# Rescheduling the attention/SGU mixer across Pool, Scalar, Vector and Tensor engines, with smaller moves in the norm and PLE steps

A Trainium2 kernel in raw Bass, reviewed for correctness before it was run.

## The reference

~~~python
import math
import jax, jax.numpy as jnp
from jax import lax
import numpy as np
D_MODEL = 1024
BATCH = 1
SEQ = 512
DEPTH = 2
ATT_HEADS = 8
ATT_KV_HEADS = 2
HEAD_DIM = 64
WINDOW = 128
ROT_DIM = HEAD_DIM // 4
ROPE_THETA = 500000.0
SGU_GROUPS = 8
SGU_GROUP_DIM = 64
CHUNK = 128
CONV_WIDTH = 3
CONV_DIM = D_MODEL
D_FF = 2816
PLE_DIM = 256
N_EVEN = (DEPTH + 1) // 2
N_ODD = DEPTH // 2
ALPHA = (2 * DEPTH) ** 0.25
BETA = (8 * DEPTH) ** -0.25
LN_EPS = 1e-5
Q_W = ATT_HEADS * HEAD_DIM
KV_W = ATT_KV_HEADS * HEAD_DIM
SGU_W = SGU_GROUPS * SGU_GROUP_DIM
AB_IN = Q_W + 2 * KV_W + 2 * SGU_W
AB_OUT = Q_W + SGU_W
kernel_name = "hybrid_gmlp_swa_shortconv_deepnorm"
def layer_norm(x, g, b):
    xf = x.astype(jnp.float32)
    mu = jnp.mean(xf, axis=-1, keepdims=True)
    var = jnp.mean(jnp.square(xf - mu), axis=-1, keepdims=True)
    y = (xf - mu) * lax.rsqrt(var + LN_EPS)
    return (y * g.astype(jnp.float32) + b.astype(jnp.float32)).astype(x.dtype)
def swiglu(x, w_gate, w_up, w_down):
    return (jax.nn.silu(x @ w_gate) * (x @ w_up)) @ w_down
def partial_rotary(x, positions):
    half = ROT_DIM // 2
    inv = jnp.power(ROPE_THETA, -jnp.arange(half, dtype=jnp.float32) * (2.0 / ROT_DIM))
    ang = positions.astype(jnp.float32)[..., None] * inv
    cos = jnp.cos(ang)[:, :, None, :]
    sin = jnp.sin(ang)[:, :, None, :]
    xf = x.astype(jnp.float32)
    x1 = xf[..., :half]
    x2 = xf[..., half:ROT_DIM]
    rot = jnp.concatenate([x1 * cos - x2 * sin, x2 * cos + x1 * sin, xf[..., ROT_DIM:]], axis=-1)
    return rot.astype(x.dtype)
def sliding_window_sink_attention(q, k, v, sinks):
    b, s = q.shape[0], q.shape[1]
    nb = s // WINDOW
    g = ATT_HEADS // ATT_KV_HEADS
    qb = q.reshape(b, nb, WINDOW, ATT_KV_HEADS, g, HEAD_DIM)
    def band(t):
        tb = t.reshape(b, nb, WINDOW, ATT_KV_HEADS, HEAD_DIM)
        prev = jnp.pad(tb, ((0, 0), (1, 0), (0, 0), (0, 0), (0, 0)))[:, :-1]
        return jnp.concatenate([prev, tb], axis=2)
    kb, vb = band(k), band(v)
    scores = jnp.einsum('bnqhgd,bnkhd->bnhgqk', qb, kb).astype(jnp.float32) * (HEAD_DIM ** -0.5)
    qi = jnp.arange(WINDOW)[:, None]
    kj = jnp.arange(2 * WINDOW)[None, :]
    diff = qi + WINDOW - kj
    blk = jnp.arange(nb)[:, None, None]
    valid = (diff >= 0) & (diff < WINDOW) & (blk * WINDOW + kj - WINDOW >= 0)
    scores = jnp.where(valid[None, :, None, None], scores, -1e30)
    sink = jnp.broadcast_to(sinks.astype(jnp.float32).reshape(1, 1, ATT_KV_HEADS, g, 1, 1),
                            scores.shape[:-1] + (1,))
    probs = jax.nn.softmax(jnp.concatenate([scores, sink], axis=-1), axis=-1)[..., :-1]
    out = jnp.einsum('bnhgqk,bnkhd->bnqhgd', probs.astype(vb.dtype), vb)
    return out.reshape(b, s, ATT_HEADS * HEAD_DIM)
def chunked_sgu(u, v, ln_g, ln_b, w_s, b_s):
    b, s = u.shape[0], u.shape[1]
    nc = s // CHUNK
    u = jax.nn.gelu(u)
    v = layer_norm(jax.nn.gelu(v), ln_g, ln_b)
    vc = v.reshape(b, nc, CHUNK, SGU_GROUPS, SGU_GROUP_DIM)
    w = w_s * jnp.tril(jnp.ones((CHUNK, CHUNK), dtype=w_s.dtype))
    mixed = jnp.einsum('gts,bcsgd->bctgd', w, vc) + jnp.transpose(b_s)[None, None, :, :, None]
    return u * mixed.reshape(b, s, SGU_W)
def short_conv_mixer(x, w_in, conv_w, w_out):
    s = x.shape[1]
    gate_b, gate_c, z = jnp.split(x @ w_in, 3, axis=-1)
    zp = jnp.pad(gate_c * z, ((0, 0), (CONV_WIDTH - 1, 0), (0, 0)))
    y = conv_w[0] * zp[:, 0:s]
    for t in range(1, CONV_WIDTH):
        y = y + conv_w[t] * zp[:, t:t + s]
    return (gate_b * y) @ w_out
def setup_inputs(seed: int = 0) -> dict:
    key = jax.random.key(seed)
    ks = jax.random.split(key, 24)
    nrm = jax.random.normal
    f32 = jnp.float32
    x = nrm(ks[0], (BATCH, SEQ, D_MODEL), f32)
    p = nrm(ks[1], (DEPTH, BATCH, SEQ, PLE_DIM), f32)
    offset = jax.random.randint(ks[2], (BATCH, 1), 0, 4096, dtype=jnp.int32)
    positions = offset + jnp.arange(SEQ, dtype=jnp.int32)[None, :]
    ln_g = 1.0 + 0.02 * nrm(ks[3], (DEPTH, 3, D_MODEL), f32)
    ln_b = 0.02 * nrm(ks[4], (DEPTH, 3, D_MODEL), f32)
    ffn_w_gate = nrm(ks[5], (DEPTH, 2, D_MODEL, D_FF), f32) * D_MODEL ** -0.5
    ffn_w_up = nrm(ks[6], (DEPTH, 2, D_MODEL, D_FF), f32) * D_MODEL ** -0.5
    ffn_w_down = nrm(ks[7], (DEPTH, 2, D_FF, D_MODEL), f32) * (D_FF ** -0.5 * BETA)
    ab_w_in = nrm(ks[8], (N_EVEN, D_MODEL, AB_IN), f32) * D_MODEL ** -0.5
    ab_sinks = nrm(ks[9], (N_EVEN, ATT_HEADS), f32)
    sgu_ln_g = 1.0 + 0.02 * nrm(ks[10], (N_EVEN, SGU_W), f32)
    sgu_ln_b = 0.02 * nrm(ks[11], (N_EVEN, SGU_W), f32)
    sgu_w_s = nrm(ks[12], (N_EVEN, SGU_GROUPS, CHUNK, CHUNK), f32) * CHUNK ** -0.5
    sgu_b_s = 1.0 + 0.1 * nrm(ks[13], (N_EVEN, SGU_GROUPS, CHUNK), f32)
    ab_w_out = nrm(ks[14], (N_EVEN, AB_OUT, D_MODEL), f32) * (AB_OUT ** -0.5 * BETA)
    sc_w_in = nrm(ks[15], (N_ODD, D_MODEL, 3 * CONV_DIM), f32) * D_MODEL ** -0.5
    sc_conv_w = nrm(ks[16], (N_ODD, CONV_WIDTH, CONV_DIM), f32) * CONV_WIDTH ** -0.5
    sc_w_out = nrm(ks[17], (N_ODD, CONV_DIM, D_MODEL), f32) * (CONV_DIM ** -0.5 * BETA)
    ple_w_proj = nrm(ks[18], (DEPTH, PLE_DIM, D_MODEL), f32) * PLE_DIM ** -0.5
    ple_w_gate = nrm(ks[19], (DEPTH, D_MODEL, D_MODEL), f32) * D_MODEL ** -0.5
    return {"x": x, "p": p, "positions": positions, "ln_g": ln_g, "ln_b": ln_b,
            "ffn_w_gate": ffn_w_gate, "ffn_w_up": ffn_w_up, "ffn_w_down": ffn_w_down,
            "ab_w_in": ab_w_in, "ab_sinks": ab_sinks, "sgu_ln_g": sgu_ln_g, "sgu_ln_b": sgu_ln_b,
            "sgu_w_s": sgu_w_s, "sgu_b_s": sgu_b_s, "ab_w_out": ab_w_out,
            "sc_w_in": sc_w_in, "sc_conv_w": sc_conv_w, "sc_w_out": sc_w_out,
            "ple_w_proj": ple_w_proj, "ple_w_gate": ple_w_gate}
def reference(x, p, positions, ln_g, ln_b, ffn_w_gate, ffn_w_up, ffn_w_down,
              ab_w_in, ab_sinks, sgu_ln_g, sgu_ln_b, sgu_w_s, sgu_b_s, ab_w_out,
              sc_w_in, sc_conv_w, sc_w_out, ple_w_proj, ple_w_gate):
    b, s = x.shape[0], x.shape[1]
    g = ATT_HEADS // ATT_KV_HEADS
    splits = [Q_W, Q_W + KV_W, Q_W + 2 * KV_W, Q_W + 2 * KV_W + SGU_W]
    for i in range(DEPTH):
        ff1 = swiglu(x, ffn_w_gate[i, 0], ffn_w_up[i, 0], ffn_w_down[i, 0])
        x = layer_norm(ALPHA * x + 0.5 * ff1, ln_g[i, 0], ln_b[i, 0])
        j = i // 2
        if i % 2 == 0:
            h = x @ ab_w_in[j]
            q, k, v, su, sv = jnp.split(h, splits, axis=-1)
            q = partial_rotary(q.reshape(b, s, ATT_HEADS, HEAD_DIM), positions)
            q = q.reshape(b, s, ATT_KV_HEADS, g, HEAD_DIM)
            k = partial_rotary(k.reshape(b, s, ATT_KV_HEADS, HEAD_DIM), positions)
            v = v.reshape(b, s, ATT_KV_HEADS, HEAD_DIM)
            att = sliding_window_sink_attention(q, k, v, ab_sinks[j])
            sgu = chunked_sgu(su, sv, sgu_ln_g[j], sgu_ln_b[j], sgu_w_s[j], sgu_b_s[j])
            mix = jnp.concatenate([att, sgu], axis=-1) @ ab_w_out[j]
        else:
            mix = short_conv_mixer(x, sc_w_in[j], sc_conv_w[j], sc_w_out[j])
        x = layer_norm(ALPHA * x + mix, ln_g[i, 1], ln_b[i, 1])
        ff2 = swiglu(x, ffn_w_gate[i, 1], ffn_w_up[i, 1], ffn_w_down[i, 1])
        x = layer_norm(ALPHA * x + 0.5 * ff2, ln_g[i, 2], ln_b[i, 2])
        x = x + (p[i] @ ple_w_proj[i]) * jax.nn.sigmoid(x @ ple_w_gate[i])
    return x
_drawn_inputs = setup_inputs
def setup_inputs(seed=0):
    import zlib
    import numpy as np
    out = dict(_drawn_inputs(seed))
    spreads = {}
    factors = {'ab_sinks': 8.0, 'sgu_ln_g': 8.0, 'sgu_ln_b': 8.0, 'sgu_b_s': 3.789}
    for name, (base, spread) in spreads.items():
        noise = np.random.default_rng([zlib.crc32(name.encode()), seed]).standard_normal(out[name].shape)
        drawn = base * np.exp(spread * noise) if base else spread * noise
        out[name] = __import__('jax').numpy.asarray(drawn.astype(out[name].dtype))
    for name, factor in factors.items():
        out[name] = (out[name] * factor).astype(out[name].dtype)
    return out
~~~

## The kernel before

This version passed the check below.

Parts that the change does not touch are left out, as marked.

~~~python
from contextlib import ExitStack
import concourse.bass as bass
import numpy as np
from concourse import mybir
F32 = mybir.dt.float32
F32R = mybir.dt.float32r
I32 = mybir.dt.int32
ALU = mybir.AluOpType
ACT = mybir.ActivationFunctionType
AX = mybir.AxisListType
P = 128
T = 512
TH = T // 2
D = 1024
DT = D // P
DEPTH = 2
D_FF = 2816
FT = D_FF // P
FT_GROUPS = (8, 8, 6)
PLE_T = 256 // P
RING = 4
SLAB = 8 * P
HEADS, KV_HEADS, HEAD_DIM = 8, 2, 64
QT = HEADS * HEAD_DIM // P
BLOCKS = T // P
UNITS = BLOCKS * QT
STEPS = UNITS // 2 + 2
ROT_HALF = 8
ROPE_THETA = 500000.0
ALPHA = (2 * DEPTH) ** 0.25
LN_EPS = 1e-5
MASKED = 1e30
MAGIC = 1.5 * 2.0 ** 23
TWO_PI = 2 * np.pi
HEAD = 3
X_CHUNKS = ((0, 1), (1, 2), (2, 4), (4, 8))
PIECES = ((0, 2), (2, 4), (4, 8))
# ... lines 38 to 63 left out
def build_program(nc, xT, pT, positions, ln_gb, w_up, w_down8, w_down6, w_mix0, w_mix1, w_ple,
                  sinks, sgu_gb, sgu_wT, sgu_b, conv_w, consts, outT):
    FIRST, AUX_ONLY, N_SLABS = plan_slabs()
# ... lines 67 to 69 left out
    with ctx:
        def sb(name, shape, dt=F32):
            return ctx.enter_context(nc.sbuf_tensor(name, shape, dt))
        def sem(name):
            return ctx.enter_context(nc.semaphore(name))
# ... lines 75 to 125 left out
        bank = [ctx.enter_context(nc.psum_tensor(f"bank{b}", [P, T], F32)) for b in range(8)]
# ... lines 127 to 141 left out
        mean2_ready = sem("mean2_ready")
        first_product, second_read, second_square = (
            sem("first_product"), sem("second_read"), sem("second_square"))
        first_normed, first_xf, first_hi, first_lo = (
            sem("first_normed"), sem("first_xf"), sem("first_hi"), sem("first_lo"))
        var_ready, std_ready, diag_ready = sem("var_ready"), sem("std_ready"), sem("diag_ready")
        spread_ready, normed_ready, xf_ready = sem("spread_ready"), sem("normed_ready"), sem("xf_ready")
        ple_done, ple_read, mixed_in = sem("ple_done"), sem("ple_read"), sem("mixed_in")
        angle_ready, table_ready = sem("angle_ready"), sem("table_ready")
        rot_done, rot_ready = sem("rot_done"), sem("rot_ready")
        v_turned, vz_ready = sem("v_turned"), sem("vz_ready")
        scores_done, scores_read, max_ready, exp_ready = (
            sem("scores_done"), sem("scores_read"), sem("max_ready"), sem("exp_ready"))
        probs_ready, turned, probsT_ready, pv_done = (
            sem("probs_ready"), sem("turned"), sem("probsT_ready"), sem("pv_done"))
        gelu_v, v_var, v_std, v_scaled, v_normed = (
            sem("gelu_v"), sem("v_var"), sem("v_std"), sem("v_scaled"), sem("v_normed"))
        gelu_u, spatial_done, spatial_read, sgu_ready = (
            sem("gelu_u"), sem("spatial_done"), sem("spatial_read"), sem("sgu_ready"))
# ... lines 161 to 173 left out
        X_OF = {"load": 0, (0, 0): 1, (0, 1): 2, (0, 2): 3, "ple": 4, (1, 0): 5, (1, 1): 6, (1, 2): 7}
        NORM_OF = {X_OF[layer, which]: 3 * layer + which for layer in range(DEPTH) for which in range(3)}
        WHOLE, FIRST_HALF, SECOND_HALF = None, 0, 1
        CHAIN = [5 * (norm // 3) + 2 * (norm % 3) for norm in range(3 * DEPTH)]
# ... lines 178 to 243 left out
        def _(pool):
# ... lines 245 to 249 left out
            def split_x(refresh, d, hi, lo, part=WHOLE):
                pool.wait_ge(x_hi_ready, DT * refresh + d + 1)
                if refresh == 0:
                    for c, (d0, _) in enumerate(X_CHUNKS):
                        if d == d0:
                            pool.wait_ge(x_loaded[c], 16)
                elif refresh != X_OF["ple"]:
                    pool.wait_ge(xf_ready, DT * NORM_OF[refresh] + d + 1)
                nc.gpsimd.tensor_tensor(tile_part(lo, d, part), tile_part(xf, d, part),
                                        tile_part(hi, d, part).bitcast(F32), ALU.subtract).then_inc(x_lo_ready, 1)
            for d in range(DT):
                split_x(0, d, a_hi, a_lo)
            nc.gpsimd.memset(kz, 0.0).then_inc(const_ready, 1)
            nc.gpsimd.memset(vz, 0.0).then_inc(const_ready, 1)
            nc.gpsimd.memset(mask, 0.0).then_inc(pool_chain, 1)
            pool.wait_ge(pool_chain, 1)
            nc.gpsimd.affine_select(out=mask[:, 0:P], in_=mask[:, 0:P], compare_op=ALU.is_gt, fill=MASKED,
                                    base=0, pattern=[[1, P]], channel_multiplier=-1).then_inc(const_ready, 1)
            nc.gpsimd.affine_select(out=mask[:, P:2 * P], in_=mask[:, P:2 * P], compare_op=ALU.is_ge,
                                    fill=MASKED, base=0, pattern=[[-1, P]],
                                    channel_multiplier=1).then_inc(const_ready, 1)
            pool.wait_ge(const_loaded, 16 * 8)
            spatial3 = spatial.rearrange("p (g t) -> p g t", g=8)
            nc.gpsimd.affine_select(out=spatial3, in_=spatial3, compare_op=ALU.is_ge, fill=0.0, base=0,
                                    pattern=[[0, 8], [1, P]], channel_multiplier=-1).then_inc(const_ready, 1)
            def norm_part(layer, which, hi, lo):
                if which < 2:
                    for d in range(DT):
                        done = DT * halved(layer, which) + d + 1
                        pool.wait_ge(first_hi, done)
                        pool.wait_ge(first_xf, done)
                        nc.gpsimd.tensor_tensor(tile_part(lo, d, FIRST_HALF), tile_part(xf, d, FIRST_HALF),
                                                tile_part(hi, d, FIRST_HALF).bitcast(F32),
                                                ALU.subtract).then_inc(first_lo, 1)
                for d in range(DT):
                    split_x(X_OF[layer, which], d, hi, lo, WHOLE if which == 2 else SECOND_HALF)
            def mixer_part():
                for tb in range(BLOCKS):
                    v = tile(v_act, tb)
                    pool.wait_ge(v_scaled, tb + 1)
                    nc.gpsimd.tensor_tensor(v, v, sgu_gain, ALU.mult).then_inc(pool_chain, 1)
                    pool.wait_ge(pool_chain, 2 + tb)
                    nc.gpsimd.tensor_tensor(v, v, sgu_bias, ALU.add).then_inc(v_normed, 1)
            for layer in range(DEPTH):
                x_hi, x_lo, o_hi, o_lo = (a_hi, a_lo, b_hi, b_lo) if layer == 0 else (b_hi, b_lo, a_hi, a_lo)
                norm_part(layer, 0, x_hi, x_lo)
                if layer == 0:
# ... lines 297 to 303 left out
        def _(act):
            def split_chunk(c):
                act.wait_ge(x_loaded[c], 16)
                for d in range(*X_CHUNKS[c]):
                    nc.scalar.activation(tile(a_hi, d), tile(xf, d), ACT.Copy).then_inc(x_hi_ready, 1)
            act.wait_ge(const_ready, 2)
            nc.scalar.activation(warm_tile[:, 0:1], mean_col[:, 0:1], ACT.Copy)
            split_chunk(0)
            for c, (k0, k1) in enumerate(PIECES):
                for j in range(HEAD):
                    act.wait_ge(head_loaded[c][j] if c < 2 else loaded[j], 16)
                    nc.scalar.activation(w_hi[:, j, k0 * P:k1 * P], raw[:, j, k0 * P:k1 * P],
                                         ACT.Copy).then_inc(head_hi if c < 2 else hi_ready, 1)
                split_chunk(c + 1)
            act.wait_ge(loaded[HEAD], 16)
            nc.scalar.activation(w_hi[:, HEAD, :], raw[:, HEAD, :], ACT.Copy).then_inc(hi_ready, 1)
            act.dma_start(ident_rot[:, :], consts).then_inc(const_loaded, 16)
            act.dma_start(gb[:, :], ln_gb).then_inc(const_loaded, 16)
# ... lines 322 to 345 left out
            def ffn(layer, half, o_hi):
                for g, ft in enumerate(FT_GROUPS):
# ... lines 348 to 357 left out
                    if layer == 0 and half == 0 and g == 0:
                        act.wait_ge(angle_ready, 1)
                        nc.scalar.activation(sin, temp[:, 0, :], ACT.Sin).then_inc(table_ready, 1)
                        nc.scalar.activation(cos, temp[:, 1, :], ACT.Sin).then_inc(table_ready, 1)
                        warm(ACT.Silu)
                    if half == 1 and g == 0:
                        act.wait_ge(p_loaded, 16 * (layer + 1))
                        nc.scalar.activation(p_hi[:, :], p_raw, ACT.Copy).then_inc(p_hi_ready, 1)
            def final_products(norm, n0, part):
                warm(ACT.Sqrt)
                for d in range(DT):
                    cols = part_of(part if d == DT - 1 else WHOLE)
                    n = n0 + d
                    if d >= 2:
                        act.wait_ge(sums_ready, 12 * norm + 2 * max(1, d - 2))
                    act.wait_ge(bank_read[n % RING], uses(n) + 1)
                    nc.scalar.activation(square[:, d % 2, cols], tile(xf, d)[:, cols],
                                         ACT.Square).then_inc(square_ready, 1)
# ... lines 376 to 382 left out
                                     bias=eps[:, scale:scale + 1]).then_inc(std_ready, 1)
            def gain_and_bias(norm, d, hi, part, signals):
                c, g0 = norm * DT + d, 3 * DEPTH * DT
                for dst, signal in ((tile_part(hi, d, part), signals[0]), (tile_part(xf, d, part), signals[1])):
                    nc.scalar.activation(dst, temp[:, d % 2, part_of(part)], ACT.Identity, scale=gb[:, c:c + 1],
                                         bias=gb[:, g0 + c:g0 + c + 1]).then_inc(signal, 1)
            def normalise(layer, which, scale, hi, next_func, extra):
                norm = 3 * layer + which
                deviation(norm, WHOLE, scale)
                warm(next_func)
                extra(-1)
                for d in range(DT):
                    act.wait_ge(normed_ready, norm * DT + d + 1)
                    gain_and_bias(norm, d, hi, WHOLE, (x_hi_ready, xf_ready))
                    extra(d)
            def normalise_halves(layer, which, scale, hi, next_func, n7):
                norm, hn = 3 * layer + which, halved(layer, which)
                deviation(norm, FIRST_HALF, scale)
                act.wait_ge(slab_done, n7 + 1)
                refill(n7)
                act.wait_ge(second_read, hn + 1)
# ... lines 404 to 414 left out
            def attention_mixer(o_hi):
                m0, h0 = FIRST["mix", 0], H_BEFORE["mix", 0]
                def take(n, dst, func=ACT.Copy):
                    act.wait_ge(slab_done, n + 1)
                    nc.scalar.activation(dst, bank[n % RING][:, :], func).then_inc(bank_read[n % RING], 1)
                def exps(u):
                    lo = P if u < QT else 0
# ... lines 422 to 429 left out
                    act.wait_ge(act_chain, 3 * u + 3)
                    nc.scalar.activation(warm_tile[:, 2:3], mean_col[:, 0:1], ACT.Copy).then_inc(exp_ready, 1)
                def turned_out(u):
                    act.wait_ge(turned, u + 1)
                    if u >= 2:
# ... lines 435 to 437 left out
                    dst = tile(probsT, u % 2).rearrange("p (g k) -> p g k", g=2)[:, :, lo:]
                    nc.scalar.activation(dst, src, ACT.Copy).then_inc(probsT_ready, 1)
                def att_out(n):
                    act.wait_ge(pv_done, QT * (n + 1))
                    dst = o_hi[:, 0:QT * T].rearrange("p (j t) -> p j t", j=QT)[:, :, n * P:(n + 1) * P]
                    src = bank[7][:, :].rearrange("p (j t) -> p j t", j=QT)
                    nc.scalar.activation(dst, src, ACT.Copy).then_inc(h_hi_ready, 1)
                for j in range(QT):
                    take(m0 + j, tile(q, j))
                    refill(m0 + j)
                take(m0 + 4, square[:, 0, :])
                refill(m0 + 4)
                for w in range(STEPS):
                    n = m0 + 5 + w
                    if w == 0:
                        take(n, gate[:, 0, :])
                    if w == 4:
                        act.wait_ge(slab_done, n + 1)
                        for tb in range(BLOCKS):
                            b = (m0 + 6 + tb) % RING
                            nc.scalar.activation(tile(v_act, tb), bank[b][:, :],
                                                 ACT.Gelu_apprx_tanh).then_inc(bank_read[b], 1)
                    if 5 <= w < 9:
                        take(n, tile(u_act, w - 5))
                    if w < 9:
                        act.wait_ge(slab_done, n + 1)
                        refill(n)
                    if w == 0:
                        act.wait_ge(v_turned, 1)
                        act.wait_ge(const_ready, 7)
                        vz4 = vz.rearrange("p (g n c) -> p g n c", g=2, n=BLOCKS)
                        src = bank[6][:, :].rearrange("p (n c) -> p n c", n=BLOCKS)
                        for g in range(2):
                            c = slice(g * HEAD_DIM, (g + 1) * HEAD_DIM)
                            nc.scalar.activation(vz4[:, g, :, c], src[:, :, c], ACT.Copy).then_inc(vz_ready, 1)
                    for u in (2 * w, 2 * w + 1):
                        if 2 <= u < UNITS + 2:
                            turned_out(u - 2)
                        if u < UNITS:
                            exps(u)
                    if w == 6:
                        act.wait_ge(v_var, 1)
                        nc.scalar.activation(sgu_std[:, :], stats2[:, :, 1], ACT.Sqrt,
                                             bias=eps[:, 0:1]).then_inc(v_std, 1)
                    if w >= 3 and w % 2 == 1:
                        att_out((w - 3) // 2)
                    if w == UNITS // 2:
                        for j in range(4):
                            act.wait_ge(bank_read[(m0 + 10 + j) % RING], uses(m0 + 10 + j) + 1)
                            nc.scalar.activation(tile(u_act, j), tile(u_act, j),
                                                 ACT.Gelu_apprx_tanh).then_inc(gelu_u, 1)
                for j in range(4):
                    act.wait_ge(sgu_ready, j + 1)
                    nc.scalar.activation(tile(o_hi, QT + j), inner[:, j % 2, :], ACT.Copy).then_inc(h_hi_ready, 1)
            def conv_mixer(o_hi):
                m0 = FIRST["mix", 1]
                def gate_and_z(n, i=0):
                    for jj in range(2):
                        g = n + 2 * jj
                        act.wait_ge(slab_done, g + 1 + RING * i)
                        act.wait_ge(bank_read[(g + 1) % RING], uses(g + 1) + i)
                        nc.scalar.activation(gate[:, jj, :], bank[g % RING][:, :],
                                             ACT.Copy).then_inc(bank_read[g % RING], 1)
                        refill(g, i)
                        act.wait_ge(slab_done, g + 2 + RING * i)
# ... lines 503 to 506 left out
                with act.Fori(0, DT // RING) as i:
                    for j in range(RING):
                        act.wait_ge(slab_done, n + j + 1 + RING * i)
                        refill(n + j, i)
                        act.wait_ge(bank_read[(n + j) % RING], uses(n + j) + 1 + i)
                        nc.scalar.activation(tile(o_hi, RING * i + j), inner[:, j % 2, :],
                                             ACT.Copy).then_inc(h_hi_ready, 1)
            def ple_step(layer):
                pp0 = FIRST["ple_proj", layer]
                def take(p):
                    if p % 4 == 3:
                        act.wait_ge(slab_done, pp0 + p // 4 + 1)
                    else:
                        act.wait_ge(ple_done, 6 * layer + 3 * (p // 4) + p % 4 + 1)
                    nc.scalar.activation(tile(ple, p), bank[4 + p % 2][:, :], ACT.Copy).then_inc(ple_read, 1)
                def after_last():
                    take(0)
                    take(1)
                def extra(d):
                    if d == -1:
                        take(2)
                        take(3)
                    if 0 <= d < 4:
                        take(4 + d)
                    if d == 1:
                        refill(pp0)
                    if d == 4:
                        refill(pp0 + 1)
                return after_last, extra
            def ple_gates(layer, o_hi):
                n0 = FIRST["ple_gate", layer]
                for d in range(DT):
                    n = n0 + d
                    act.wait_ge(slab_done, n + 1)
                    if d >= 2:
                        act.wait_ge(mixed_in, DT * layer + d - 1)
                    nc.scalar.activation(gate[:, d % 2, :], bank[n % RING][:, :],
                                         ACT.Sigmoid).then_inc(bank_read[n % RING], 1)
                    if d == DT - 1:
                        warm(ACT.Silu)
                    refill(n)
                    if layer == 0:
                        act.wait_ge(mixed_in, DT * layer + d + 1)
                        nc.scalar.activation(tile(o_hi, d), tile(xf, d), ACT.Copy).then_inc(x_hi_ready, 1)
            for layer in range(DEPTH):
                x_hi, o_hi = (a_hi, b_hi) if layer == 0 else (b_hi, a_hi)
# ... lines 553 to 569 left out
        def _(dve):
# ... lines 571 to 679 left out
            def variance(norm, part):
# ... lines 681 to 685 left out
                link(nc.vector.tensor_copy(mean, statistics_bank(0, part)))
                nc.vector.tensor_tensor(mean2, mean, mean, ALU.mult).then_inc(mean2_ready, 1)
                diagonal(0, mean, part)
                dve.wait_ge(mean2_ready, c + 1)
# ... lines 690 to 697 left out
            def norm_tile(norm, d, part, xf_signal, xf_count, signal):
# ... lines 699 to 702 left out
                if d >= 2:
                    dve.wait_ge(xf_signal, xf_count + d - 1)
                link(nc.vector.tensor_tensor(t, tile_part(xf, d, part), spread_bank(0, part), ALU.subtract))
                if d == 0:
                    dve.wait_ge(spread_ready, 2 * c + 2)
                nc.vector.tensor_tensor(t, t, spread_bank(1, part), ALU.mult).then_inc(signal, 1)
            def normalise(layer, which, n7):
                norm = 3 * layer + which
                variance(norm, WHOLE)
                inverse_deviation(norm, WHOLE)
                for d in range(DT):
                    norm_tile(norm, d, WHOLE, xf_ready, norm * DT, normed_ready)
                    if d == 2:
                        refill(n7)
                        refill(n7 + 1)
                    if d == 4:
                        refill(n7 + 2)
            def normalise_halves(layer, which, n7, first, scale):
                norm, hn = 3 * layer + which, halved(layer, which)
                variance(norm, FIRST_HALF)
                inverse_deviation(norm, FIRST_HALF)
                dve.wait_ge(slab_done, n7 + 1)
                add_into(tile(xf, DT - 1)[:, TH:T], bank[4][:, TH:T], first, scale).then_inc(second_read, 1)
                for d in range(DT):
# ... lines 727 to 730 left out
                        inverse_deviation(norm, SECOND_HALF)
                for d in range(DT):
                    norm_tile(norm, d, SECOND_HALF, xf_ready, norm * DT, normed_ready)
                    if d == 2:
                        refill(n7)
            def attention_mixer(o_hi, o_lo):
                m0, h0 = FIRST["mix", 0], H_BEFORE["mix", 0]
                def rotate(r, src):
                    b = bank[4 + r % 2]
                    if r < QT:
                        dve.wait_ge(bank_read[(m0 + r) % RING], uses(m0 + r) + 1)
                    link(nc.vector.tensor_tensor(temp[:, 0, :], src, cos, ALU.mult))
                    dve.wait_ge(rot_done, r + 1)
                    link(nc.vector.tensor_tensor(temp[:, 1, :], b[:, :], sin, ALU.mult))
                    if r < QT:
                        nc.vector.tensor_tensor(src, temp[:, 0, :], temp[:, 1, :], ALU.add).then_inc(rot_ready, 1)
                        dve.wait_ge(rot_ready, r + 1)
                    else:
                        for g in range(2):
                            rows = slice(g * HEAD_DIM, (g + 1) * HEAD_DIM)
                            nc.vector.tensor_tensor(kz[rows, g * T:(g + 1) * T], temp[rows, 0, :],
                                                    temp[rows, 1, :], ALU.add).then_inc(rot_ready, 1)
                def mask_and_max(u):
                    par, j = u % 2, u % QT
                    lo = P if u < QT else 0
                    view = inner[:, par, :].rearrange("p (g k) -> p g k", g=2)[:, :, lo:]
                    src = bank[4 + par][:, :].rearrange("p (g k) -> p g k", g=2)[:, :, lo:]
                    dve.wait_ge(scores_done, u + 1)
                    nc.vector.scalar_tensor_tensor(
                        out=view, in0=src, scalar=-HEAD_DIM ** -0.5,
                        in1=mask[:, lo:2 * P].unsqueeze(1).broadcast_to([P, 2, 2 * P - lo]),
                        op0=ALU.mult, op1=ALU.add).then_inc(scores_read, 1)
                    dve.wait_ge(scores_read, u + 1)
                    link(nc.vector.tensor_reduce(sm[:, par, 0:2], view, AX.X, ALU.min))
# ... lines 765 to 767 left out
                def normalise_probs(u):
# ... lines 769 to 773 left out
                    for g in range(2):
# ... lines 775 to 777 left out
                        if g == 0:
                            link(ins)
                    ins.then_inc(probs_ready, 1)
                def att_out(n):
                    dve.wait_ge(h_hi_ready, h0 + n + 1)
# ... lines 783 to 788 left out
                dve.wait_ge(const_ready, 10)
                dve.wait_ge(table_ready, 2)
                for j in range(3):
                    refill(m0 + j)
# ... lines 793 to 799 left out
                def spatial(j):
                    for cp in range(2):
                        dve.wait_ge(spatial_done, 2 * j + cp + 1)
                        for g in range(2):
# ... lines 804 to 806 left out
                            bias = spatial_bias[rows, j * P:(j + 1) * P].unsqueeze(1).broadcast_to([HEAD_DIM, 2, P])
                            nc.vector.tensor_tensor(dst, src, bias, ALU.add).then_inc(spatial_read, 1)
                    dve.wait_ge(spatial_read, 4 * j + 4)
                    dve.wait_ge(gelu_u, j + 1)
                    nc.vector.tensor_tensor(inner[:, j % 2, :], temp[:, j % 2, :], tile(u_act, j),
                                            ALU.mult).then_inc(sgu_ready, 1)
                def spatial_low(j):
                    dve.wait_ge(h_hi_ready, h0 + BLOCKS + j + 1)
                    nc.vector.tensor_tensor(tile(o_lo, QT + j), inner[:, j % 2, :], tile(o_hi, QT + j).bitcast(F32),
                                            ALU.subtract).then_inc(h_lo_ready, 1)
                for w in range(STEPS):
                    if w < 9:
                        refill(m0 + 5 + w)
                    if w == 7:
                        dve.wait_ge(v_std, 1)
                        link(nc.vector.reciprocal(sgu_rstd[:, :], sgu_std[:, :]))
                        for tb in range(BLOCKS):
                            v = tile(v_act, tb)
                            nc.vector.tensor_scalar(v, v, stats2[:, tb, 0:1], sgu_rstd[:, tb:tb + 1],
                                                    ALU.subtract, ALU.mult).then_inc(v_scaled, 1)
                    if w < UNITS // 2:
                        mask_and_max(2 * w)
                        mask_and_max(2 * w + 1)
                        normalise_probs(2 * w)
                        normalise_probs(2 * w + 1)
                    if w == 5:
                        for tb in range(BLOCKS):
                            b = (m0 + 6 + tb) % RING
                            dve.wait_ge(bank_read[b], uses(m0 + 6 + tb) + 1)
                            link(nc.vector.bn_stats(stats6[:, tb, :], tile(v_act, tb)))
                            ins = nc.vector.bn_aggr(stats2[:, tb, :], stats6[:, tb, :])
                            if tb < BLOCKS - 1:
                                link(ins)
                        ins.then_inc(v_var, 1)
                    if w >= 3 and w % 2 == 1:
                        att_out((w - 3) // 2)
                    if w == UNITS // 2:
                        spatial(0)
                spatial(1)
                for j in range(4):
                    spatial_low(j)
                    if j + 2 < 4:
                        spatial(j + 2)
            def conv_mixer(o_hi, o_lo):
# ... lines 851 to 854 left out
                with dve.Fori(0, DT // 2) as i:
                    for jj in range(2):
                        n = m0 + 2 * jj
                        b = (n + 1) % RING
                        refill(n, i)
                        dve.wait_ge(bank_read[n % RING], uses(n) + 1 + i)
                        dve.wait_ge(slab_done, n + 2 + RING * i)
                        z0 = jj * (T + 2)
                        nc.vector.tensor_tensor(zpad[:, z0 + 2:z0 + 2 + T], gate[:, jj, :], bank[b][:, :],
                                                ALU.mult).then_inc(bank_read[b], 1)
                        refill(n + 1, i)
                        dve.wait_ge(bank_read[b], uses(n + 1) + 1 + i)
                        k = 2 * i + jj
                        y = tile(conv_y, k)
# ... lines 869 to 921 left out
        def _(pe):
            X_SPLIT, H_SPLIT = (x_hi_ready, x_lo_ready), (h_hi_ready, h_lo_ready)
# ... lines 924 to 1042 left out
            def finish_meansq(norm, part):
                if part is SECOND_HALF:
                    pe.wait_ge(second_square, halved(norm // 3, norm % 3) + 1)
                else:
                    pe.wait_ge(square_ready, DT * (norm + 1))
                add_statistics(square[:, 1, :], 1, part, False, True).then_inc(meansq_ready, 1)
            def spread(norm, which, part=WHOLE):
                pe.wait_ge(diag_ready, 2 * (CHAIN[norm] + (part or 0)) + which + 1)
                nc.tensor.matmul(spread_bank(which, part), ones[:, :], square[:, which, part_of(part)],
                                 start=True, stop=True).then_inc(spread_ready, 1)
            def keep_warm(count, n):
                pe.wait_ge(bank_read[n % RING], uses(n) + 1)
                for _ in range(count):
                    nc.tensor.matmul(bank[n % RING][:, :], warm_rhs[:, 0:P], warm_rhs[:, :], start=True, stop=True)
            def last_slab(norm, n7, hi, lo, tiles=DT):
                slab(n7, hi, lo, tiles=tiles, midway=lambda: add_sums(norm, WHOLE))
            def last_slab_halves(norm, n7, hi, lo, tiles=DT):
                wait_slab(n7)
                hooks = {(1, 1): lambda: add_sums(norm, FIRST_HALF),
                         (1, 2): lambda: finish_mean(norm, n7, FIRST_HALF),
# ... lines 1063 to 1066 left out
                        if (part, k) in hooks:
                            hooks[part, k]()
                        last = three_passes(bank[b][:, part_of(part)], n7 % RING, slice(k * P, (k + 1) * P),
                                            tile_part(hi, k, part), tile_part(lo, k, part), k == 0, k == tiles - 1)
                    last.then_inc(first_product if part == FIRST_HALF else slab_done, 1)
                spread(norm, 1, FIRST_HALF)
                add_sums(norm, SECOND_HALF)
                finish_mean(norm, n7, SECOND_HALF)
                finish_meansq(norm, SECOND_HALF)
                keep_warm(2, n7 - 1)
            def final_slabs(norm, n, hi, lo, tiles, ready, part):
                for j in range(DT - 1):
                    slab(n + j, hi, lo, tiles=tiles, ready=ready if j == 0 else None)
                (last_slab if part is WHOLE else last_slab_halves)(norm, n + DT - 1, hi, lo, tiles)
            def attention_mixer(x, o):
                m0, h0 = FIRST["mix", 0], H_BEFORE["mix", 0]
                vz4 = vz.rearrange("p (g n c) -> p g n c", g=2, n=BLOCKS)
                def rotate(r):
                    n = m0 + r
                    pe.wait_ge(bank_read[n % RING], uses(n) + 1)
                    if r >= 2:
                        pe.wait_ge(rot_ready, r - 1)
                    src = tile(q, r) if r < QT else square[:, 0, :]
                    nc.tensor.matmul(bank[4 + r % 2][:, :], rotT, src, start=True, stop=True).then_inc(rot_done, 1)
                def turn_v():
                    pe.wait_ge(bank_read[(m0 + 5) % RING], uses(m0 + 5) + 1)
                    for n in range(BLOCKS):
                        last = nc.tensor.transpose(bank[6][:, n * P:(n + 1) * P], gate[:, 0, n * P:(n + 1) * P], ident)
                    last.then_inc(v_turned, 1)
                def sgu_v_slab(r):
                    n = m0 + 6 + r
                    if r == 0:
                        for tb in range(BLOCKS):
                            pe.wait_ge(bank_read[(n + tb) % RING], uses(n + tb))
                    pe.wait_ge(lo_ready, n + 1)
                    for kk in range(2):
# ... lines 1103 to 1145 left out
                                                tile(probsT, u % 2)[:, c], start=(g, kb) == parts[0],
                                                stop=(g, kb) == parts[-1])
                    last.then_inc(pv_done, 1)
                slabs_by_half(0, 0, m0, *x)
                rotate(0)
                rotate(1)
                slab(m0 + 4, *x)
                rotate(2)
                rotate(3)
                rotate(4)
                def spatial_product(j):
                    for cp in range(2):
                        if j > 0:
                            pe.wait_ge(spatial_read, 4 * (j - 1) + 2 * cp + 2)
                        for cc in range(2):
                            c = 2 * cp + cc
                            last = nc.tensor.matmul(bank[4 + cp][:, cc * 2 * P:(cc + 1) * 2 * P],
                                                    v_act[:, c * T + j * P:c * T + (j + 1) * P],
                                                    spatial[:, 2 * j * P:(2 * j + 2) * P], start=True, stop=True)
                        last.then_inc(spatial_done, 1)
                for w in range(STEPS):
                    if 1 <= w < 5:
                        sgu_v_slab(w - 1)
                    elif w < 9:
                        slab(m0 + 5 + w, *x)
                    if w == 0:
                        turn_v()
                    for u in (2 * w, 2 * w + 1):
                        if u < UNITS:
                            scores(u)
                        if 2 <= u < UNITS + 2:
                            turn_probs(u - 2)
                        if u >= 4:
                            weighted_values(u - 4)
                    if w == UNITS // 2:
                        pe.wait_ge(v_normed, BLOCKS)
                        pe.wait_ge(scores_read, UNITS)
                        spatial_product(0)
                spatial_product(1)
                spatial_product(2)
                n = FIRST["mix_out", 0]
                slabs_by_tile(n, H_SPLIT, lambda k: h0 + BLOCKS + max(0, k - QT + 1), *o,
                              {QT: lambda: spatial_product(3)})
                for d in range(3, DT - 1):
                    slab(n + d, *o)
                last_slab_halves(1, n + DT - 1, *o)
            def conv_mixer(x, o):
                n, h0 = FIRST["mix", 1], H_BEFORE["mix", 1]
                slabs_by_half(1, 0, n, *x)
                with pe.Fori(0, (3 * DT - RING) // RING) as i:
                    for j in range(RING):
                        slab(n + RING + j, *x, i=i)
# ... lines 1198 to 1242 left out
def kernel(x, p, positions, ln_g, ln_b, ffn_w_gate, ffn_w_up, ffn_w_down, ab_w_in, ab_sinks, sgu_ln_g,
# ... lines 1244 to 1299 left out
    for name, a in arrays.items():
        a = np.ascontiguousarray(a)
        feed[name] = a
        args.append(nc.dram_tensor(name, a.shape, mybir.dt.from_np(a.dtype), kind="ExternalInput").ap())
    args.append(nc.dram_tensor("outT", (P, DT, T), F32, kind="ExternalOutput").ap())
# ... lines 1305 to 1308 left out
~~~

## The change

The change shortens the critical path through the layer-0 mixer. Pool takes over two of the five cosine products of the rotary step, the key rotation moves into the middle of a weight slab, and the Scalar engine drains transposed probabilities at the top of each step. The SGU gelu and its statistics are arranged so that the first PSUM bank is freed early and the variance is ready one step sooner. Weight refills, PLE copies and the spatial products are shifted to places where their engines would otherwise wait.

~~~diff
--- before.py
+++ after.py
@@ -147,9 +147,9 @@
         var_ready, std_ready, diag_ready = sem("var_ready"), sem("std_ready"), sem("diag_ready")
         spread_ready, normed_ready, xf_ready = sem("spread_ready"), sem("normed_ready"), sem("xf_ready")
         ple_done, ple_read, mixed_in = sem("ple_done"), sem("ple_read"), sem("mixed_in")
         angle_ready, table_ready = sem("angle_ready"), sem("table_ready")
-        rot_done, rot_ready = sem("rot_done"), sem("rot_ready")
+        rot_done, rot_ready, in_phase_ready = sem("rot_done"), sem("rot_ready"), sem("in_phase_ready")
         v_turned, vz_ready = sem("v_turned"), sem("vz_ready")
         scores_done, scores_read, max_ready, exp_ready = (
             sem("scores_done"), sem("scores_read"), sem("max_ready"), sem("exp_ready"))
         probs_ready, turned, probsT_ready, pv_done = (
@@ -283,8 +283,14 @@
                                                 ALU.subtract).then_inc(first_lo, 1)
                 for d in range(DT):
                     split_x(X_OF[layer, which], d, hi, lo, WHOLE if which == 2 else SECOND_HALF)
             def mixer_part():
+                m0 = FIRST["mix", 0]
+                pool.wait_ge(table_ready, 2)
+                for r in (3, QT):
+                    pool.wait_ge(bank_read[(m0 + r) % RING], uses(m0 + r) + 1)
+                    nc.gpsimd.tensor_tensor(inner[:, r - 3, :], tile(q, r) if r < QT else square[:, 0, :], cos,
+                                            ALU.mult).then_inc(in_phase_ready, 1)
                 for tb in range(BLOCKS):
                     v = tile(v_act, tb)
                     pool.wait_ge(v_scaled, tb + 1)
                     nc.gpsimd.tensor_tensor(v, v, sgu_gain, ALU.mult).then_inc(pool_chain, 1)
@@ -388,8 +394,9 @@
                                          bias=gb[:, g0 + c:g0 + c + 1]).then_inc(signal, 1)
             def normalise(layer, which, scale, hi, next_func, extra):
                 norm = 3 * layer + which
                 deviation(norm, WHOLE, scale)
+                extra(-2)
                 warm(next_func)
                 extra(-1)
                 for d in range(DT):
                     act.wait_ge(normed_ready, norm * DT + d + 1)
@@ -448,16 +455,16 @@
                 take(m0 + 4, square[:, 0, :])
                 refill(m0 + 4)
                 for w in range(STEPS):
                     n = m0 + 5 + w
+                    if 1 <= w < STEPS:
+                        turned_out(2 * w - 2)
                     if w == 0:
                         take(n, gate[:, 0, :])
                     if w == 4:
                         act.wait_ge(slab_done, n + 1)
-                        for tb in range(BLOCKS):
-                            b = (m0 + 6 + tb) % RING
-                            nc.scalar.activation(tile(v_act, tb), bank[b][:, :],
-                                                 ACT.Gelu_apprx_tanh).then_inc(bank_read[b], 1)
+                        b = (m0 + 6) % RING
+                        nc.scalar.activation(tile(v_act, 0), bank[b][:, :], ACT.Copy).then_inc(bank_read[b], 1)
                     if 5 <= w < 9:
                         take(n, tile(u_act, w - 5))
                     if w < 9:
                         act.wait_ge(slab_done, n + 1)
@@ -470,20 +477,27 @@
                         for g in range(2):
                             c = slice(g * HEAD_DIM, (g + 1) * HEAD_DIM)
                             nc.scalar.activation(vz4[:, g, :, c], src[:, :, c], ACT.Copy).then_inc(vz_ready, 1)
                     for u in (2 * w, 2 * w + 1):
-                        if 2 <= u < UNITS + 2:
+                        if u % 2 == 1 and 2 <= u < UNITS + 2:
                             turned_out(u - 2)
                         if u < UNITS:
                             exps(u)
-                    if w == 6:
+                    if w == 4:
+                        act.wait_ge(bank_read[(m0 + 6) % RING], uses(m0 + 6) + 1)
+                        nc.scalar.activation(tile(v_act, 0), tile(v_act, 0), ACT.Gelu_apprx_tanh).then_inc(gelu_v, 1)
+                        for tb in range(1, BLOCKS):
+                            b = (m0 + 6 + tb) % RING
+                            nc.scalar.activation(tile(v_act, tb), bank[b][:, :],
+                                                 ACT.Gelu_apprx_tanh).then_inc(bank_read[b], 1)
+                    if w == 5:
                         act.wait_ge(v_var, 1)
                         nc.scalar.activation(sgu_std[:, :], stats2[:, :, 1], ACT.Sqrt,
                                              bias=eps[:, 0:1]).then_inc(v_std, 1)
                     if w >= 3 and w % 2 == 1:
                         att_out((w - 3) // 2)
-                    if w == UNITS // 2:
-                        for j in range(4):
+                    if w >= UNITS // 2:
+                        for j in (0, 1) if w == UNITS // 2 else (2, 3):
                             act.wait_ge(bank_read[(m0 + 10 + j) % RING], uses(m0 + 10 + j) + 1)
                             nc.scalar.activation(tile(u_act, j), tile(u_act, j),
                                                  ACT.Gelu_apprx_tanh).then_inc(gelu_u, 1)
                 for j in range(4):
@@ -520,16 +534,17 @@
                         act.wait_ge(ple_done, 6 * layer + 3 * (p // 4) + p % 4 + 1)
                     nc.scalar.activation(tile(ple, p), bank[4 + p % 2][:, :], ACT.Copy).then_inc(ple_read, 1)
                 def after_last():
                     take(0)
-                    take(1)
                 def extra(d):
+                    if d == -2:
+                        take(1)
                     if d == -1:
                         take(2)
                         take(3)
                     if 0 <= d < 4:
                         take(4 + d)
-                    if d == 1:
+                    if d == -1:
                         refill(pp0)
                     if d == 4:
                         refill(pp0 + 1)
                 return after_last, extra
@@ -708,13 +723,13 @@
                 nc.vector.tensor_tensor(t, t, spread_bank(1, part), ALU.mult).then_inc(signal, 1)
             def normalise(layer, which, n7):
                 norm = 3 * layer + which
                 variance(norm, WHOLE)
+                refill(n7)
                 inverse_deviation(norm, WHOLE)
                 for d in range(DT):
                     norm_tile(norm, d, WHOLE, xf_ready, norm * DT, normed_ready)
-                    if d == 2:
-                        refill(n7)
+                    if d == 0:
                         refill(n7 + 1)
                     if d == 4:
                         refill(n7 + 2)
             def normalise_halves(layer, which, n7, first, scale):
@@ -736,20 +751,24 @@
             def attention_mixer(o_hi, o_lo):
                 m0, h0 = FIRST["mix", 0], H_BEFORE["mix", 0]
                 def rotate(r, src):
                     b = bank[4 + r % 2]
-                    if r < QT:
+                    if r < 3:
                         dve.wait_ge(bank_read[(m0 + r) % RING], uses(m0 + r) + 1)
-                    link(nc.vector.tensor_tensor(temp[:, 0, :], src, cos, ALU.mult))
+                        in_phase = temp[:, 0, :]
+                        link(nc.vector.tensor_tensor(in_phase, src, cos, ALU.mult))
+                    else:
+                        dve.wait_ge(in_phase_ready, r - 2)
+                        in_phase = inner[:, r - 3, :]
                     dve.wait_ge(rot_done, r + 1)
                     link(nc.vector.tensor_tensor(temp[:, 1, :], b[:, :], sin, ALU.mult))
                     if r < QT:
-                        nc.vector.tensor_tensor(src, temp[:, 0, :], temp[:, 1, :], ALU.add).then_inc(rot_ready, 1)
+                        nc.vector.tensor_tensor(src, in_phase, temp[:, 1, :], ALU.add).then_inc(rot_ready, 1)
                         dve.wait_ge(rot_ready, r + 1)
                     else:
                         for g in range(2):
                             rows = slice(g * HEAD_DIM, (g + 1) * HEAD_DIM)
-                            nc.vector.tensor_tensor(kz[rows, g * T:(g + 1) * T], temp[rows, 0, :],
+                            nc.vector.tensor_tensor(kz[rows, g * T:(g + 1) * T], in_phase[rows, :],
                                                     temp[rows, 1, :], ALU.add).then_inc(rot_ready, 1)
                 def mask_and_max(u):
                     par, j = u % 2, u % QT
                     lo = P if u < QT else 0
@@ -814,11 +833,20 @@
                     dve.wait_ge(h_hi_ready, h0 + BLOCKS + j + 1)
                     nc.vector.tensor_tensor(tile(o_lo, QT + j), inner[:, j % 2, :], tile(o_hi, QT + j).bitcast(F32),
                                             ALU.subtract).then_inc(h_lo_ready, 1)
                 for w in range(STEPS):
-                    if w < 9:
-                        refill(m0 + 5 + w)
-                    if w == 7:
+                    if w == 5:
+                        dve.wait_ge(gelu_v, 1)
+                        for tb in range(BLOCKS):
+                            if tb > 0:
+                                b = (m0 + 6 + tb) % RING
+                                dve.wait_ge(bank_read[b], uses(m0 + 6 + tb) + 1)
+                            link(nc.vector.bn_stats(stats6[:, tb, :], tile(v_act, tb)))
+                            ins = nc.vector.bn_aggr(stats2[:, tb, :], stats6[:, tb, :])
+                            if tb < BLOCKS - 1:
+                                link(ins)
+                        ins.then_inc(v_var, 1)
+                    if w == 6:
                         dve.wait_ge(v_std, 1)
                         link(nc.vector.reciprocal(sgu_rstd[:, :], sgu_std[:, :]))
                         for tb in range(BLOCKS):
                             v = tile(v_act, tb)
@@ -828,17 +856,10 @@
                         mask_and_max(2 * w)
                         mask_and_max(2 * w + 1)
                         normalise_probs(2 * w)
                         normalise_probs(2 * w + 1)
-                    if w == 5:
-                        for tb in range(BLOCKS):
-                            b = (m0 + 6 + tb) % RING
-                            dve.wait_ge(bank_read[b], uses(m0 + 6 + tb) + 1)
-                            link(nc.vector.bn_stats(stats6[:, tb, :], tile(v_act, tb)))
-                            ins = nc.vector.bn_aggr(stats2[:, tb, :], stats6[:, tb, :])
-                            if tb < BLOCKS - 1:
-                                link(ins)
-                        ins.then_inc(v_var, 1)
+                    if w < 9:
+                        refill(m0 + 5 + w)
                     if w >= 3 and w % 2 == 1:
                         att_out((w - 3) // 2)
                     if w == UNITS // 2:
                         spatial(0)
@@ -1072,9 +1093,9 @@
                 spread(norm, 1, FIRST_HALF)
                 add_sums(norm, SECOND_HALF)
                 finish_mean(norm, n7, SECOND_HALF)
                 finish_meansq(norm, SECOND_HALF)
-                keep_warm(2, n7 - 1)
+                keep_warm(1, n7 - 1)
             def final_slabs(norm, n, hi, lo, tiles, ready, part):
                 for j in range(DT - 1):
                     slab(n + j, hi, lo, tiles=tiles, ready=ready if j == 0 else None)
                 (last_slab if part is WHOLE else last_slab_halves)(norm, n + DT - 1, hi, lo, tiles)
@@ -1151,9 +1172,8 @@
                 rotate(1)
                 slab(m0 + 4, *x)
                 rotate(2)
                 rotate(3)
-                rotate(4)
                 def spatial_product(j):
                     for cp in range(2):
                         if j > 0:
                             pe.wait_ge(spatial_read, 4 * (j - 1) + 2 * cp + 2)
@@ -1166,9 +1186,9 @@
                 for w in range(STEPS):
                     if 1 <= w < 5:
                         sgu_v_slab(w - 1)
                     elif w < 9:
-                        slab(m0 + 5 + w, *x)
+                        slab(m0 + 5 + w, *x, midway=(lambda: rotate(QT)) if w == 0 else None)
                     if w == 0:
                         turn_v()
                     for u in (2 * w, 2 * w + 1):
                         if u < UNITS:
@@ -1181,12 +1201,11 @@
                         pe.wait_ge(v_normed, BLOCKS)
                         pe.wait_ge(scores_read, UNITS)
                         spatial_product(0)
                 spatial_product(1)
-                spatial_product(2)
                 n = FIRST["mix_out", 0]
                 slabs_by_tile(n, H_SPLIT, lambda k: h0 + BLOCKS + max(0, k - QT + 1), *o,
-                              {QT: lambda: spatial_product(3)})
+                              {2: lambda: spatial_product(2), QT: lambda: spatial_product(3)})
                 for d in range(3, DT - 1):
                     slab(n + d, *o)
                 last_slab_halves(1, n + DT - 1, *o)
             def conv_mixer(x, o):
~~~

## The check

The check is the build for the chip, then a run in the instruction-level simulator with its race detector on. The run must end, and the outputs must be finite and agree with the reference within bounds. The ways it can end:

A. it passes
B. a data race: two accesses to the same memory (SBUF, PSUM or DRAM) that nothing orders, a PSUM bank conflict among them
C. a semaphore race: a wait that different increments can meet, or an increment or clear that is not ordered with a wait and can change what the wait sees
D. deadlock or hang: instructions wait on each other for ever, whether the build finds the cycle, the simulator stops, or the run times out
E. NaN or inf turns up in an output or on the way
F. wrong values: finite, but they differ from the reference by more than the check allows
G. a read of memory that was never written or still holds another tile's data, or an access out of bounds
H. the build refuses the kernel: no space, an operand or instruction that the hardware rules do not allow, or a check of the builder such as low-precision accumulation
I. the chip stops the program with an error

## The review, before the run

**Constants.** `BLOCKS` = 512/128 = 4 and `QT` = 8·64/128 = 4. So `UNITS` = 16, `STEPS` = 16//2+2 = 10, and every mixer loop runs w = 0..9.

**Least trusted place: the Scalar engine's moved `turned_out`.**
- The old code called `turned_out(u - 2)` under `if 2 <= u < UNITS + 2` for u = 2w and 2w+1. That covers units 0..15. At w = 9, u is 18 and 19, so nothing was called.
- The new code handles odd u under the old guard: units 1, 3, ..., 15, the last at w = 8. That half is right.
- The even units come from `if 1 <= w < STEPS: turned_out(2 * w - 2)`. For w = 1..8 this gives 0, 2, ..., 14. For w = 9 the guard 9 < 10 holds, so it calls `turned_out(16)`, a unit that does not exist.
- `turned_out(16)` begins with `act.wait_ge(turned, u + 1)`, that is `turned >= 17`.
- The Tensor engine still calls `turn_probs(u - 2)` under `if 2 <= u < UNITS + 2`, so units 0..15. The body of `turn_probs` is not shown, but the wait of u+1 for unit u fits only one increment per unit, so `turned` stops at 16.
- The Scalar engine is in order and stops at the top of w = 9. It never reaches `att_out(3)`, the second pair of `gelu_u` increments, or the SGU copies into `o_hi`.
- The Tensor engine then waits in the `mix_out` slabs on `h_hi_ready`, and the Vector engine waits in its last `att_out`. Nothing can raise `turned`.

**Could anything fail earlier?**
- `inner` from Pool: the earlier users are the feed-forward readers. Pool reaches `mixer_part` only after `norm_part(0, 0)`, whose `xf_ready` waits follow the down projection. Safe.
- `inner` read then overwritten: `rotate(3)` and `rotate(4)` wait on `in_phase_ready` 1 and 2. `mask_and_max` overwrites `inner` only after `scores_done`, which should follow `rot_ready` from the key add. Safe.
- `tile(q, 3)` and `square[:, 0, :]`: Pool waits for the Scalar copy through `bank_read[...] >= uses(m0 + r) + 1`. The in-place Vector write of q3 comes after `in_phase_ready`. Safe.
- Pool operands: only SBUF. The Trainium skill, "PSUM — Partial Sum Buffer", says GpSimd cannot reach PSUM, and no PSUM operand is given. `cos` is covered by `table_ready >= 2`.
- `rotate(QT)` midway in slab m0+5: it writes bank 4 while the slab uses a ring bank. It waits `rot_ready >= 3`, which the Vector engine's `rotate(2)` supplies. There is no cycle: slab m0+5 needs `refill(m0+1)` and the Scalar engine's `take(m0+1)`, and the rotation in it also `take(m0+4)`, none of which waits for this slab.
- `v_act` tile 0: Copy, then a wait on the same engine's `bank_read`, then in-place Gelu with `gelu_v`. The Vector engine waits on `gelu_v`, then on three `bank_read` values for tiles 1..3. Safe.
- Freeing of banks: slab m0+10 needs only the early Copy. Slab m0+11, at w = 6, needs the Gelu of tile 1 from the Scalar engine's w = 4. Safe.
- `v_var`/`v_std`: Vector statistics open w = 5, Scalar Sqrt comes after the exps of w = 5, and the Vector reciprocal opens w = 6. No cycle.
- Late `refill(m0 + 5 + w)` on Vector: it feeds slab m0+9+w, four steps later. It depends only on work of step w and earlier steps. Safe.
- Even `turned_out` before `take`, w = 1..8: of that Tensor-engine step, unit 2w-2 needs only the slab, scores, `turn_probs` and, from w = 2, `weighted_values(2w-4)`. These do not need the current `take`. Safe.
- `keep_warm(1, ...)` removes one dummy matmul. No count depends on it.
- The PLE and `normalise` moves run after the mixer, beyond the point where the Scalar engine stops. Part of their Tensor-engine order is hidden.

No arithmetic changes, so numerics are not a concern.

Chances: A 2%, B 2%, C 1%, D 93%, E 0.5%, F 0.5%, G 0.5%, H 0.5%, I 0%.

Forecast: D

## The result

The version deadlocked.

~~~text
DeadlockException: Deadlock detected!
simulate(): machine quiescent with 47 timeline(s) still parked — deadlock:
  core 0 I-1686: parked on SemWait { wait: SyncWait { sync_type: semaphore, id: 145, ant_name: Some("first_hi"), wait_mode: sem_ge_imm, wait_value: Some(9), wait_reg: None }, receive_overhead_ns: 8 }
  core 0 I-2498: parked on SemWait { wait: SyncWait { sync_type: semaphore, id: 168, ant_name: Some("turned"), wait_mode: sem_ge_imm, wait_value: Some(17), wait_reg: None }, receive_overhead_ns: 4 }
  core 0 I-445: parked on SemWait { wait: SyncWait { sync_type: semaphore, id: 118, ant_name: Some("hi_ready"), wait_mode: sem_ge_reg, wait_value: None, wait_reg: Some("SP_tmp_442") }, receive_overhead_ns: 0 }
  core 0 I-4818: parked on SemWait { wait: SyncWait { sync_type: semaphore, id: 125, ant_name: Some("h_hi_ready"), wait_mode: sem_ge_imm, wait_value: Some(26), wait_reg: None }, receive_overhead_ns: 7 }
  core 0 I-4820: parked on DeviceAcquire { device: Engine { engine: DVE, component: WAIT_STAGE }, role: OTHER, parts: DeviceParts { mask: 65535, mode: 0 } }
  core 0 I-4821: parked on DeviceAcquire { device: Engine { engine: DVE, component: WAIT_STAGE }, role: OTHER, parts: DeviceParts { mask: 65535, mode: 0 } }
  core 0 I-4823: parked on DeviceAcquire { device: Engine { engine: DVE, component: WAIT_STAGE }, role: OTHER, parts: DeviceParts { mask: 65535, mode: 0 } }
  core 0 I-4824: parked on DeviceAcquire { device: Engine { engine: DVE, component: WAIT_STAGE }, role: OTHER, parts: DeviceParts { mask: 65535, mode: 0 } }
  core 0 I-4826: parked on DeviceAcquire { device: Engine { engine: DVE, component: WAIT_STAGE }, role: OTHER, parts: DeviceParts { mask: 65535, mode: 0 } }
  core 0 I-8545: parked on DeviceAcquire { device: Engine { engine: PE, component: WAIT_STAGE }, role: OTHER, parts: DeviceParts { mask: 65535, mode: 0 } }
  core 0 I-8545: parked on SemWait { wait: SyncWait { sync_type: semaphore, id: 125, ant_name: Some("h_hi_ready"), wait_mode: sem_ge_imm, wait_value: Some(26), wait_reg: None }, receive_overhead_ns: 29 }
  core 0 I-8546: parked on DeviceAcquire { device: Engine { engine: PE, component: WAIT_STAGE }, role: OTHER, parts: DeviceParts { mask: 65535, mode: 0 } }
  core 0 I-8547: parked on DeviceAcquire { device: Engine { engine: PE, component: WAIT_STAGE }, role: OTHER, parts: DeviceParts { mask: 65535, mode: 0 } }
  core 0 I-8548: parked on DeviceAcquire { device: Engine { engine: PE, component: WAIT_STAGE }, role: OTHER, parts: DeviceParts { mask: 65535, mode: 0 } }
[cut]
~~~

## The repair

A later version passed the same check. Against the failing version:

~~~diff
--- before.py
+++ after.py
@@ -450,19 +450,19 @@
                     src = bank[7][:, :].rearrange("p (j t) -> p j t", j=QT)
                     nc.scalar.activation(dst, src, ACT.Copy).then_inc(h_hi_ready, 1)
                 for j in range(QT):
                     take(m0 + j, tile(q, j))
                     refill(m0 + j)
                 take(m0 + 4, square[:, 0, :])
                 refill(m0 + 4)
                 for w in range(STEPS):
                     n = m0 + 5 + w
-                    if 1 <= w < STEPS:
+                    if 1 <= w <= UNITS // 2:
                         turned_out(2 * w - 2)
                     if w == 0:
                         take(n, gate[:, 0, :])
                     if w == 4:
                         act.wait_ge(slab_done, n + 1)
                         b = (m0 + 6) % RING
                         nc.scalar.activation(tile(v_act, 0), bank[b][:, :], ACT.Copy).then_inc(bank_read[b], 1)
                     if 5 <= w < 9:
                         take(n, tile(u_act, w - 5))
~~~

## Why

**The fault.** The change split the Scalar engine's call to `turned_out`. For odd u the old guard stayed: `if u % 2 == 1 and 2 <= u < UNITS + 2:`. For even u the call moved to the top of the step, under a guard written in w:

`if 1 <= w < STEPS:` / `turned_out(2 * w - 2)`

`BLOCKS` is 4 and `QT` is 4, so `UNITS` is 16 and `STEPS` is 16 // 2 + 2 = 10. The old guard on u = 2w, `2 <= u < UNITS + 2`, means 1 <= w <= 8. The new guard also admits w = 9, and there the call is `turned_out(16)`. Units run from 0 to 15.

**The arithmetic of the message.** `turned_out(u)` opens with `act.wait_ge(turned, u + 1)`, so unit 16 waits for 17. The report shows I-2498 parked on `turned` with `wait_value: Some(17)`. On the Tensor engine, `turn_probs(u - 2)` is still called under `2 <= u < UNITS + 2`. It is called for units 0 to 15, the last at w = 8. One increment per unit makes 16, and no later call exists.

**Who waits for whom.**
- Scalar: at w = 9 `turned_out(16)` comes first. `att_out((w - 3) // 2)`, that is `att_out(3)`, comes later in the same trip and holds the fourth `h_hi_ready` increment of the mixer. The second pair of `gelu_u` increments comes after that. None of these is reached.
- Vector: at w = 9 its own `att_out(3)` waits for `h0 + n + 1`. With `h0` = 22, the 22 hidden tiles of one feed-forward half (the definition of `H_BEFORE` is left out), this is 26. I-4818 is parked on `h_hi_ready` at 26, with instructions held at the DVE wait stage.
- Tensor: after the step loop and `spatial_product(1)`, `slabs_by_tile` asks for `h0 + BLOCKS + max(0, k - QT + 1)`. For k = 0 this is also 26, the value on which I-8545 is parked.
- Pool: the `first_hi` wait for 9 fits d = 0 of the second halved norm, 8·1 + 0 + 1. Pool has therefore passed `mixer_part` and waits for work beyond the mixer.
- The register wait on `hi_ready` carries an SP register name. Its target value is not printed, and it fits a weight load held behind the stalled refills.

So this is not a ring of mutual waits. The Scalar engine waits for an event that no instruction produces, and the others wait for what follows it in the Scalar engine's order.

**The repair.** One line changes: `if 1 <= w <= UNITS // 2:`. It admits w = 1 to 8, hence units 0, 2, ..., 14. The odd branch supplies 1, 3, ..., 15, so each of the 16 units is taken out once. This cures the fault, because the call without a producer is gone and no wait was lowered.

The repair touches nothing else. The Pool cosine products, the moved key rotation, the Gelu and statistics order, the refills, the PLE copies and `keep_warm(1, ...)` all remain, and that version passed. They are not the cause.

**Not settled.** The body of `turn_probs` is left out and the report does not print the final value of `turned`. One increment per unit is inferred from the waits and from the version before, which passed. The full list of 47 parked timelines is cut.

## On a chip

Yes, it would hang there too: the wait for 17 on `turned` has no matching increment in the program, so the Scalar engine would stop and the run would end in the runtime's execution timeout. This rests on the counts in the code, with one increment per unit in the hidden `turn_probs` inferred, and on the Trainium skill's "Debugging Trainium Hangs", which names unsatisfiable semaphore waits as a cause of kernel hangs; no chip run is shown.

## The review in hindsight

The review was right in cause and letter. The deciding step was to enumerate both halves of the split call over w = 0..9 against the old guard: "the guard 9 < 10 holds, so it calls `turned_out(16)`, a unit that does not exist." It then compared the wait with the producer's range, "`turned` stops at 16", and marked that the body of `turn_probs` was hidden.

The predicted followers also match the report: the Tensor engine on `h_hi_ready` in the `mix_out` slabs and the Vector engine in its last `att_out`, both at 26. The review named the semaphore for the Tensor engine and the call for the Vector engine, but not the number, which needs `h0`, and the definition of `H_BEFORE` is left out.

Its closing of the other suspicions within the mixer is borne out by the repaired version, which kept all those moves and passed. It left the PLE and `normalise` moves open because part of their order was hidden, and the passing repair answers that as well.

## What to carry to other kernels

When a call moves from an inner loop over units to an outer loop over steps, rewrite its guard by substitution and list the first and last index it now yields. A pipelined loop may hold extra drain steps, here `STEPS` = `UNITS // 2 + 2`, and then the loop bound is not the bound of every stage in it. For each semaphore wait that moved, compare the largest awaited value with the total number of increments the producer can make. In a deadlock report with many parked instructions, look for the awaited value that no producer can ever reach; the others may only be queued behind it.
